# A change to a kernel

A Trainium2 kernel in raw Bass. Each change is traced through the code before it is run; then its result is given, and at the end why.

## The inputs

From the reference program:

~~~python
D_MODEL = 1024
BATCH = 1
SEQ = 2048
DEPTH = 1
DEC_BATCH = 1
DEC_SEQ = 512
PAST_LEN = 128
MIX_WIDTH = D_MODEL
RET_WIDTH = MIX_WIDTH // 2
RET_HEADS = 4
RET_DK = RET_WIDTH // RET_HEADS
RET_DV = RET_WIDTH // RET_HEADS
RET_CHUNK = 128
MLA_HEADS = 8
MLA_D_NOPE = 64
MLA_D_ROPE = 32
MLA_D_V = (MIX_WIDTH - RET_WIDTH) // MLA_HEADS
MLA_Q_LORA = D_MODEL // 4
MLA_KV_LORA = D_MODEL // 8
MLA_BLOCK_Q = 128
N_EXPERTS = 16
EXPERT_FF = D_MODEL
EC_CAPACITY_FACTOR = 2
ROPE_BASE = 10000.0
LN_EPS = 1e-5
RMS_EPS = 1e-6
DN_ALPHA = (2.0 * DEPTH) ** 0.25
DN_BETA = (8.0 * DEPTH) ** -0.25
IN_COLS = 4 * RET_WIDTH + MLA_Q_LORA + MLA_KV_LORA + MLA_D_ROPE
kernel_name = "hymba_retnet_mla_ec_moe_encoder"
_drawn_inputs = setup_inputs
def setup_inputs(seed: int = 0) -> dict:
    key = jax.random.key(seed)
    ks = jax.random.split(key, 24)
    f32 = jnp.float32
    nrm = lambda k, shape, scale: jax.random.normal(k, shape, f32) * scale
    decay_base = jnp.asarray(np.log(2.0 ** (5 + np.arange(RET_HEADS)) - 1.0), f32)
    return {
        "x_prompt": nrm(ks[0], (BATCH, SEQ, D_MODEL), 1.0),
        "x_sample": nrm(ks[1], (DEC_BATCH, DEC_SEQ, D_MODEL), 1.0),
        "w_in": nrm(ks[2], (DEPTH, D_MODEL, IN_COLS), D_MODEL ** -0.5),
        "ret_decay_fwd": decay_base[None] + nrm(ks[3], (DEPTH, RET_HEADS), 0.1),
        "ret_decay_bwd": decay_base[None] + nrm(ks[4], (DEPTH, RET_HEADS), 0.1),
        "ret_gn_w": 1.0 + nrm(ks[5], (DEPTH, RET_WIDTH), 0.01),
        "mla_q_norm_w": 1.0 + nrm(ks[6], (DEPTH, MLA_Q_LORA), 0.01),
        "mla_w_uq": nrm(ks[7], (DEPTH, MLA_Q_LORA, MLA_HEADS * (MLA_D_NOPE + MLA_D_ROPE)), MLA_Q_LORA ** -0.5),
        "mla_kv_norm_w": 1.0 + nrm(ks[8], (DEPTH, MLA_KV_LORA), 0.01),
        "mla_w_ukv": nrm(ks[9], (DEPTH, MLA_KV_LORA, MLA_HEADS * (MLA_D_NOPE + MLA_D_V)), MLA_KV_LORA ** -0.5),
        "mla_out_norm_w": 1.0 + nrm(ks[10], (DEPTH, MLA_HEADS * MLA_D_V), 0.01),
        "w_out": nrm(ks[11], (DEPTH, MIX_WIDTH, D_MODEL), MIX_WIDTH ** -0.5 * DN_BETA),
        "ln1_w": 1.0 + nrm(ks[12], (DEPTH, D_MODEL), 0.01),
        "ln1_b": nrm(ks[13], (DEPTH, D_MODEL), 0.01),
        "w_router": nrm(ks[14], (DEPTH, D_MODEL, N_EXPERTS), D_MODEL ** -0.5),
        "w_gate": nrm(ks[15], (DEPTH, N_EXPERTS, D_MODEL, EXPERT_FF), D_MODEL ** -0.5),
        "w_up": nrm(ks[16], (DEPTH, N_EXPERTS, D_MODEL, EXPERT_FF), D_MODEL ** -0.5),
        "w_down": nrm(ks[17], (DEPTH, N_EXPERTS, EXPERT_FF, D_MODEL), EXPERT_FF ** -0.5 * DN_BETA),
        "ln2_w": 1.0 + nrm(ks[18], (DEPTH, D_MODEL), 0.01),
        "ln2_b": nrm(ks[19], (DEPTH, D_MODEL), 0.01),
    }
def setup_inputs(seed=0):
    import zlib
    import numpy as np
    out = dict(_drawn_inputs(seed))
    spreads = {}
    factors = {'ret_gn_w': 8.0,
     'mla_q_norm_w': 8.0,
     'mla_kv_norm_w': 7.296,
     'mla_out_norm_w': 8.0,
     'ln1_w': 4.835,
     'ln1_b': 5.082,
     'ln2_w': 5.783,
     'ln2_b': 5.681}
    for name, (base, spread) in spreads.items():
        noise = np.random.default_rng([zlib.crc32(name.encode()), seed]).standard_normal(out[name].shape)
        drawn = base * np.exp(spread * noise) if base else spread * noise
        out[name] = __import__('jax').numpy.asarray(drawn.astype(out[name].dtype))
    for name, factor in factors.items():
        out[name] = (out[name] * factor).astype(out[name].dtype)
    return out
~~~

## The kernel

This version passes the check below. Parts that the changes do not touch are left out, as marked.

~~~python
from contextlib import ExitStack
import concourse.bass as bass
from concourse import mybir
F32 = mybir.dt.float32
F32R = mybir.dt.float32r
BF16 = mybir.dt.bfloat16
F16 = mybir.dt.float16
I32 = mybir.dt.int32
ALU = mybir.AluOpType
ACT = mybir.ActivationFunctionType
AX = mybir.AxisListType.X
P = 128
D = 1024
DK = D // P
SEQ_P, SEQ_S = 2048, 512
T = SEQ_P + SEQ_S
NT = T // P
# ... lines 18 to 20 left out
QL, KVL, KR = 256, 128, 32
LAT = QL + KVL + KR
MH, MN, MV = 8, 64, 64
# ... lines 24 to 28 left out
MSCALE = float(MN + KR) ** -0.5
# ... lines 30 to 35 left out
def wait_from_one(eng, sem, n):
    if isinstance(n, int) and n <= 0:
        return
    eng.wait_ge(sem, n)
def wait_apart(eng, sem, n, passed):
    eng.wait_ge(sem, n).then_inc(passed, 1)
# ... lines 42 to 53 left out
class Core:
# ... lines 55 to 58 left out
    def sem(self, name):
        self.counted.append(self.nc.alloc_semaphore(name))
        return self.counted[-1]
# ... lines 62 to 66 left out
    def free_ended(self, still_waited):
        ended = self.ended + [sem for sem in self.lasting if sem not in still_waited]
        self.lasting = [sem for sem in self.lasting if sem in still_waited]
# ... lines 70 to 86 left out
def split_weights(c, ph, name, src, hi, lo, width, n_stage=2):
    stage = [c.shared[:, width * b:width * (b + 1)] for b in range(n_stage)]
    loaded = [c.sem(f"{name}_loaded{b}") for b in range(n_stage)]
    hi_made, lo_made = c.sem(name + "_hi_made"), c.sem(name + "_lo_made")
    rows = src.rearrange("(k p) n -> k p n", p=P)
    def load(sp, first, past):
        for k in range(first, past):
            wait_from_one(sp, lo_made, k - n_stage + 1)
            sp.dma_start(stage[k % n_stage], rows[k]).then_inc(loaded[k % n_stage], 16)
# ... lines 96 to 104 left out
    return load, make_hi, make_lo, hi_made, lo_made
# ... lines 106 to 108 left out
def retention_forward_phase(c):
# ... lines 110 to 112 left out
    with ExitStack() as ph:
# ... lines 114 to 119 left out
        ident_in, const_in, decays_in = (c.sem(n) for n in ("ident_in", "const_in", "decays_in"))
        ln_steps, log_steps, exps, tables = (c.sem(n) for n in ("ln_steps", "log_steps", "exp_steps", "tables"))
# ... lines 122 to 139 left out
        x_in = [c.sem(f"a_x_in{b}") for b in range(2)]
        rt_in = [c.sem(f"a_rt_in{b}") for b in range(2)]
        rec_out = c.rec_out = [c.lasting_sem(f"a_rec_out{b}") for b in range(2)]
        xT_out = [c.sem(f"a_xT_out{b}") for b in range(2)]
        early_in = c.sem("a_early_in")
# ... lines 145 to 147 left out
        s = {n: c.sem("a_" + n) for n in names}
# ... lines 149 to 168 left out
        with nc.Block(no_gpsimd_drain=True) as block:
# ... lines 170 to 211 left out
            def _(pe):
                def turn(t, b, arrived):
                    pe.wait_ge(x_in[b], arrived)
# ... lines 215 to 220 left out
                def project(t, b, g, bank, done, bank_read):
                    if not isinstance(t, int) or t >= 2:
                        pe.wait_ge(bank_read, t)
                    for k in range(DK):
                        cols = slice(g * RW, (g + 1) * RW)
# ... lines 226 to 279 left out
                def project_first():
                    cols = [slice(g * RW, (g + 1) * RW) for g in range(3)]
# ... lines 282 to 459 left out
def retention_backward_phase(c, latents):
# ... lines 461 to 464 left out
    big = c.big = c.w_then_q.enter_context(nc.sbuf_tensor("w_then_q", [P, DK * W], F32R))
# ... lines 466 to 468 left out
    d["kn"] = nc.dram_tensor("kn", (2, MH * MN, T), F32, kind="Internal").ap()
    d["kr"] = nc.dram_tensor("kr", (2, KR, T), F32, kind="Internal").ap()
    d["qn"] = nc.dram_tensor("qn", (2, MH * MN, T), F32, kind="Internal").ap()
    d["qr"] = nc.dram_tensor("qr", (2, MH * KR, T), F32, kind="Internal").ap()
    d["v"] = nc.dram_tensor("v", (2, NT, P, MH * MV), F32, kind="Internal").ap()
    with ExitStack() as ph:
# ... lines 475 to 483 left out
        rt = [sb(f"rope_kr{b}", [P, 2, KR]) for b in range(4)]
# ... lines 485 to 490 left out
        kr_rot, kr_rot2 = sb("kr_rot", [P, KR]), sb("kr_rot2", [P, KR])
# ... lines 492 to 496 left out
        kr = [sb(f"kr_pair{b}", [KR, 2, P], F32R) for b in range(2)]
# ... lines 498 to 510 left out
        pair = [cq_hi[:, :, 2 * D:T], cq_lo[:, :, 2 * D:T], pair2[:]]
# ... lines 512 to 515 left out
        turned1 = krT[:, 2 * D:T]
# ... lines 517 to 524 left out
        x_in = [c.sem(f"b_x_in{b}") for b in range(2)]
        rt_in = [c.sem(f"b_rt_in{b}") for b in range(4)]
        rec_in = [c.sem(f"b_rec_in{b}") for b in range(2)]
        ret_out = [c.lasting_sem(f"b_ret_out{b}") for b in range(2)]
        raw_in = [c.sem(f"b_raw_in{b}") for b in range(6)]
        kr_out = [c.lasting_sem(f"b_kr_out{b}") for b in range(2)]
        cos_sin_in = [c.sem(f"b_cos_sin_in{b}") for b in range(2)]
# ... lines 532 to 538 left out
        s = {n: c.sem("b_" + n) for n in names}
# ... lines 540 to 544 left out
        at_block = lambda u: slice((3 - u % 4) * P, (4 - u % 4) * P)
# ... lines 546 to 554 left out
        def uq_parts(k, dst):
# ... lines 556 to 558 left out
            for g in range(2):
                hh = h + g
                parts.append((src[:, g, :, 0:MN], dst[:, :, hh * MN:(hh + 1) * MN]))
                for a in range(2):
                    at = 512 + 256 * a + KR * hh
                    parts.append((src[:, g, :, MN + KR * a:MN + KR * (a + 1)], dst[:, :, at:at + KR]))
# ... lines 565 to 590 left out
        with nc.Block(no_gpsimd_drain=True) as block:
            @block.sync
            def _(sp):
# ... lines 594 to 614 left out
                def load_cos_sin(i):
# ... lines 616 to 618 left out
                    cols = slice((NB - 1 - i) * 512, (NB - i) * 512)
                    for a in range(2):
                        for g in range(4):
                            sp.dma_start(cos_sin[b][KR * g:KR * (g + 1), a, :], d["rope_qT"][KR * a:KR * (a + 1), cols]
                                         ).then_inc(cos_sin_in[b], 16)
                def store_pair(u, what):
                    i, step = preps(u)
                    tb = NB - 1 - i
                    cols = slice(tb * 512, (tb + 1) * 512)
# ... lines 628 to 630 left out
                    elif what == "R":
                        dst = d["qr"][:, P * (step // 2):P * (step // 2 + 1), cols].rearrange("a p n -> p a n")
                    else:
                        dst = d["kn" if what == "K" else "qn"][:, P * step:P * (step + 1), cols].rearrange(
# ... lines 635 to 683 left out
            def _(g):
# ... lines 685 to 688 left out
                k_hi, q_hi = cq_hi[:, 1, :], big[:, 0:T]
                KQ, first = MN + KR, slice(0, 512)
                g.dma_start(k_hi[0:MN, :].bitcast(F32), d["kn"][0, 0:MN, :]).then_inc(c.head0_in, 16)
                g.dma_start(k_hi[MN:KQ, :].bitcast(F32), d["kr"][0]).then_inc(c.head0_in, 16)
                wait_stored(g, NT + 1, "Q")
                g.dma_start(q_hi[0:MN, first].bitcast(F32), d["qn"][0, 0:MN, first]).then_inc(c.head0_in, 16)
                wait_stored(g, NT + 2, "R")
                g.dma_start(q_hi[MN:KQ, first].bitcast(F32), d["qr"][0, 0:KR, first]).then_inc(c.head0_in, 16)
            @block.tensor
            def _(pe):
# ... lines 699 to 712 left out
                def prepare(u, what):
# ... lines 714 to 723 left out
                    if what == "V":
# ... lines 725 to 727 left out
                        cols = slice(step * P, (step + 1) * P)
                        ins = mm3(pe, out, (ckv_ring[b][0][:, cols], ckv_ring[b][1][:, cols]), wv, True, True)
                    elif what == "K":
                        cols = slice(step * P, (step + 1) * P)
                        ins = mm3(pe, out, (wk[0][:, cols], wk[1][:, cols]), ckv_ring[b], True, True)
                    else:
                        at = step * P if what == "Q" else 512 + (step % 2) * 256 + (step // 2) * P
                        cols = slice(at, at + P)
# ... lines 736 to 749 left out
                for u in range(LAST):
# ... lines 751 to 770 left out
                    if before:
# ... lines 772 to 777 left out
                        pe.transpose(ps[0:KR, 5, 3 * P:4 * P], lat[1 - b][:, 3 * P:LAT], c.ident
# ... lines 779 to 791 left out
            def _(a):
# ... lines 793 to 816 left out
                for u in range(LAST):
# ... lines 818 to 828 left out
                    if before:
# ... lines 830 to 842 left out
                        a.activation(kr[1 - b][:, 0, :], ps[0:KR, 5, 3 * P:4 * P], ACT.Copy
# ... lines 844 to 864 left out
            def _(v):
# ... lines 866 to 893 left out
                for u in range(LAST):
# ... lines 895 to 925 left out
                    if before:
# ... lines 927 to 936 left out
                        v.tensor_tensor(kr[1 - b][:, 1, :], ps[0:KR, 5, 3 * P:4 * P], kr[1 - b][:, 0, :].bitcast(F32),
# ... lines 938 to 940 left out
                    if now:
# ... lines 942 to 955 left out
                        half = KR // 2
# ... lines 957 to 990 left out
                        else:
                            wait_from_one(v, s["rope_summed"], n)
                            v.tensor_tensor(turned2[:], ps[:, prep_bank(item_no[u, what]), :], cos_sin[i % 2][:, 1, :],
                                            ALU.mult).then_inc(s["rope_turned"], 1)
                            v.wait_ge(s["rope_turned"], u - PREP0 + 1)
                            v.tensor_tensor(turned1, turned1, turned2[:], ALU.add).then_inc(s["rope_summed"], 1)
                            m = pair_no[u, what]
                            v.wait_ge(s["pair_hi_made"], m + 1)
                            v.tensor_tensor(pair[home[m]][:, 1, :], turned1, pair[home[m]][:, 0, :].bitcast(F32), ALU.subtract
                                            ).then_inc(s["pair_lo_made"], 1)
NB = T // 512
SLOTS = 4 * 8 + 2
UNITS = 4 * 8 + 2
BLOCK_OF = [j // 8 for j in range(SLOTS)]
PREP_MISC = 2 * NB + 3 + 1
def key_tile(j):
    return 2 * (j % 8) if j < 32 else NTP + 2 * (j - 32)
def head_plan():
    units = [[] for _ in range(SLOTS)]
    misc = [[] for _ in range(SLOTS)]
    def place(start, todo):
        for n, u in enumerate(todo):
            extra = len(todo) - 6
            units[start + (n // 2 if n < 2 * extra else n - extra)].append(u)
    place(0, [(False, 1, r) for r in range(8)])
    place(8, [(False, 2, r) for r in range(8)])
    place(16, [(False, 3, r) for r in range(8)] + [(False, 4, r) for r in range(2)])
    place(24, [(True, 0, r) for r in range(8)])
    for n, j in enumerate((1, 2, 3, 4, 5)):
        misc[j].append(("K", True, n))
    misc[6].append(("row", False, 1))
    misc[9].append(("out", False, 0))
    for n, j in enumerate((10, 11, 12, 13, 15)):
        misc[j].append(("Q", True, n))
    misc[14].append(("row", False, 2))
    misc[17].append(("out", False, 1))
    for n, j in enumerate((18, 19, 20)):
        misc[j].append(("V", True, n))
    misc[22].append(("row", False, 3))
    misc[24].append(("row", False, 4))
    misc[25].append(("out", False, 2))
    misc[30].append(("row", True, 0))
    misc[33].append(("out", False, 3))
    return units, misc
def attention_phase(c, latents):
    nc, d = c.nc, c.d
    ps = c.psum
    c.clear_semaphores()
    KQ = MN + KR
    AHEAD = 14
    LATE = 2
    FIRST = AHEAD - LATE
    FIRST_ROW_AT = 10
    TOTAL = MH * SLOTS
    d["max_row"] = nc.dram_tensor("max_row", (2, 512), F32, kind="Internal").ap()
    starts = [(h * SLOTS + 8 * qb, h, qb) for h in range(MH) for qb in range(NB)]
    with ExitStack() as ph:
        sb = lambda n, s, dt=F32: ph.enter_context(nc.sbuf_tensor(n, s, dt))
        big = c.big
        qT = [(big[:, 0:T], big[:, T:2 * T]), (sb("qT_hi1", [P, T], F32R)[:], sb("qT_lo1", [P, T], F32R)[:])]
        kT = [(latents[0][:, 1 - b, :], latents[1][:, 1 - b, :]) for b in range(2)]
        VW = 2 * MV + 2
        vals = [(sb(f"v_lo_hi{b}", [P, NT, VW], F32R), sb(f"gap_v{b}", [P, 24]))[0] for b in range(2)]
        wide = lambda at: at.rearrange("p (z n) -> p z n", z=2)
        added = [wide(latents[4][:, D * b:D * (b + 1)]) for b in range(2)]
        added_up = [latents[4][:, 2 * D:T], sb("added_up1", [P, 512])[:]]
        ones = sb("ones_col", [P, 64])
        p_hi, p_lo = ([wide(latents[2 + a][:, D * b:D * (b + 1)]) for b in range(2)]
                      + [wide(big[:, 2 * T + a * D:2 * T + (a + 1) * D]), sb(f"p_{n}3", [P, 2, 512], F32R)[:]]
                      for a, n in enumerate(("hi", "lo")))
        pieces = [[sb(f"added_piece{k}{b}", [P, 512], BF16) for k in range(3)] for b in range(2)]
        ones_bf = sb("ones_bf", [P, 2], BF16)
        o_a = [sb(f"o_a{b}", [P, 512]) for b in range(2)]
        o_b = [sb(f"o_b{b}", [MV + 1, 512]) for b in range(2)]
        small = sb("small_part", [P, 4])
        o = [sb(f"o_sb{b}", [P, 4, MV]) for b in range(2)]
        mx, den = sb("mx", [P, 8]), sb("den", [P, 4])
        mx4 = [sb(f"mx4_{b}", [P, 4], F32R) for b in range(2)]
        hi_in = [c.sem(f"m_hi_in{b}") for b in range(2)]
        lo_in = [c.sem(f"m_lo_in{b}") for b in range(2)]
        v_in = [c.sem(f"m_v_in{b}") for b in range(2)]
        o_out = c.o_out = [c.lasting_sem(f"m_o_out{b}") for b in range(2)]
        c.o_stores = 16 * (NB * MH) // 2
        rest_in, ahead_in = c.sem("m_rest_in"), c.sem("m_ahead_in")
        AHEAD_LOADS = {SLOTS * (n // 2 + 1) + 22 + 2 * (n % 2): n for n in range(DK)}
        FIRST_CAT = SLOTS * (MH - 1) + 20
        names = ("constant_rows scored hi_made raw_made lo_made mixed unit_scored unit_reduced mx4_made "
                 "o_taken out_turned half_taken small_taken sums_made den_made half_added o_summed o_made p_added p_added_up "
                 "first_made rest_made second_made third_made ones_set first_row_turned first_row_taken").split()
        s = {n: c.sem("m_" + n) for n in names}
        row_out = [c.sem(f"m_row_out{b}") for b in range(2)]
        row_in = [c.sem(f"m_row_in{b}") for b in range(2)]
        NBH = NB * MH
        def block_no(g):
            return (g // SLOTS) * NB + BLOCK_OF[g % SLOTS]
        row_slot = {min(g0 + (7 if qb < 4 else 1), TOTAL - 1) - AHEAD + 1: n for n, (g0, h, qb) in enumerate(starts)}
        last_of = [g0 + (7 if qb < 4 else 1) for g0, h, qb in starts]
        WHOLE = NBH - 2
        turn_at = [g + (2 if n >= WHOLE else 6 if n % NB < 3 else 7) for n, g in enumerate(last_of)]
        turn_slot = {g: n for n, g in enumerate(turn_at)}
        out_slot = {g + 1: n for n, g in enumerate(turn_at)}
        first_slot = {g + 2: n for n, g in enumerate(last_of) if n < WHOLE}
        second_slot = {g + (4 if n % NB < 3 else 5): n for n, g in enumerate(last_of) if n < WHOLE}
        adds_before, n_adds = [], 0
        for g0, h, qb in starts:
            adds_before.append(n_adds)
            n_adds += 7 if qb < 4 else 1
        def wait_p_free(eng, g):
            if g >= 4:
                n = block_no(g - 4)
                eng.wait_ge(s["mixed"], g - 3)
                eng.wait_ge(s["p_added"], adds_before[n] + max(g - 4 - starts[n][0], 1))
        def unit_bank(n):
            return (5, 0, 2)[n % 3] if n < FIRST else 5
        c.free_ended(c.stores_waited_later + c.o_out)
        with nc.Block(no_gpsimd_drain=True) as block:
            @block.sync
            def _(sp):
                def load(h, i):
                    b, w = h % 2, i // 3 if i < 6 else i - 6
                    rows, rot, heads = slice(MN * h, MN * (h + 1)), slice(KR * h, KR * (h + 1)), slice(MV * h, MV * (h + 1))
                    arrived = (hi_in, lo_in)[w][b]
                    if i in (0, 3):
                        sp.dma_start(kT[b][w][0:MN, :].bitcast(F32), d["kn"][w, rows, :]).then_inc(arrived, 16)
                    elif i in (1, 4):
                        sp.dma_start(qT[b][w][0:MN, :].bitcast(F32), d["qn"][w, rows, :]).then_inc(arrived, 16)
                    elif i in (2, 5):
                        sp.dma_start(qT[b][w][MN:KQ, :].bitcast(F32), d["qr"][w, rot, :]).then_inc(arrived, 16)
                    else:
                        sp.dma_start(vals[b][:, :, MV * (1 - w):MV * (2 - w)].bitcast(F32),
                                     d["v"][w, :, :, heads].rearrange("t p e -> p t e")).then_inc(v_in[b], 16)
                def load_shared(b, w):
                    sp.dma_start(kT[b][w][MN:KQ, :].bitcast(F32), d["kr"][w]).then_inc((hi_in, lo_in)[w][b], 16)
                def turn_row(n):
                    _, h, qb = starts[n]
                    dst = qT[h % 2][0][KQ:KQ + 1, 512 * qb:512 * (qb + 1)].bitcast(F32).rearrange("o (q p) -> o q p", q=4)
                    by_tile = d["max_row"][n % 2].rearrange("(p q) -> q p", q=4).unsqueeze(0)
                    sp.wait_ge(s["mx4_made"], n + 1)
                    sp.dma_start(d["max_row"][n % 2].rearrange("(p q) -> p q", q=4), mx4[n % 2][:].bitcast(F32)
                                 ).then_inc(row_out[n % 2], 16)
                    sp.wait_ge(row_out[n % 2], 16 * ((n + 1) // 2))
                    sp.dma_start(dst, by_tile, allow_slow_non_contiguous=True).then_inc(row_in[n % 2], 16)
                def store_out(n):
                    g0, h, qb = starts[n]
# ... lines 1135 to 1147 stand in the diff
                        if row_slot[g] > 0:
                            turn_row(row_slot[g])
                        else:
# ... lines 1151 to 1156 stand in the diff
                        store_out(out_slot[g])
                    if g in AHEAD_LOADS:
                        k = AHEAD_LOADS[g]
                        sp.dma_start(wo_raw(c, k), d["w_out"][k * P:(k + 1) * P, :]).then_inc(ahead_in, 16)
                    if g == FIRST_CAT:
                        sp.dma_start(feature_weights(c), d["feature_w"]).then_inc(ahead_in, 16)
                        sp.dma_start(first_cat(c)[:, 0:RW], d["ret"][0]).then_inc(ahead_in, 16)
                        for b in range(2):
                            sp.wait_ge(o_out[b], 16 * sum(1 for n in range(NBH) if n % 2 == b and turn_at[n] + 1 <= g))
                        sp.dma_start(first_cat(c)[:, RW:D], d["o"][0].rearrange("p h e -> p (h e)")
                                     ).then_inc(ahead_in, 16)
                    if g >= SLOTS and j == 3 and h < MH - 1:
                        sp.wait_ge(s["scored"], h * SLOTS)
                        sp.wait_ge(s["mixed"], h * SLOTS)
                    if g >= 0 and h < MH - 1 and j % 2 == 1 and 3 <= j < 19:
                        load(h + 1, (j - 3) // 2)
                sp.wait_ge(ahead_in, 16 * (DK + 3))
            def arrivals(h):
                return 64 + (h // 2) * 48
            @block.tensor
            def _(pe):
                def unit(n):
                    h, j = n // SLOTS, n % SLOTS
                    b, qb, r = h % 2, BLOCK_OF[j], j % 8
                    if n == 0:
                        pe.wait_ge(c.head0_in, 64)
                    elif j == 0:
                        pe.wait_ge(hi_in[b], arrivals(h) - (64 if b == 0 else 0))
                    if n == 8:
                        pe.wait_ge(rest_in, 32)
                    wait_from_one(pe, s["unit_reduced"], n if n >= FIRST else n - 2)
                    wait_from_one(pe, s["o_summed"], sum(1 for g in turn_slot if g + AHEAD <= n))
                    for z in range(2):
                        if qb < 4:
                            qt, kb = 4 * qb + r // 2, 2 * (r % 2) + z
                        else:
                            qt, kb = NTP + 2 * r + z, 4
                        ins = pe.matmul(ps[:, unit_bank(n) + z, :], qT[b][0][0:KQ, qt * P:(qt + 1) * P],
                                        kT[b][0][0:KQ, kb * 512:(kb + 1) * 512], start=True, stop=True)
                    ins.then_inc(s["unit_scored"], 1)
                def turn_first_row():
                    pe.wait_ge(s["mx4_made"], 1)
                    for q in range(4):
                        ins = pe.matmul(ps[0:1, 7, q * P:(q + 1) * P], mx4[0][:, q:q + 1].bitcast(F32), c.ident,
                                        start=True, stop=True)
                    ins.then_inc(s["first_row_turned"], 1)
                def score(g, half):
                    h, j = g // SLOTS, g % SLOTS
                    b, qb = h % 2, BLOCK_OF[j]
                    if half == 0:
                        if j % 8 == 0:
                            n = block_no(g)
                            if n == 0:
                                pe.wait_ge(s["first_row_taken"], 1)
                            else:
                                pe.wait_ge(row_in[n % 2], 16 * ((n + 1) // 2))
                        if j == 0:
                            pe.wait_ge(lo_in[b], arrivals(h))
                            if h < 2:
# ... lines 1216 to 1221 stand in the diff
                    ins = mm3(pe, ps[:, 2 * (g % 2) + half, :], (kT[b][0][0:KQ + 1, rows], kT[b][1][0:KQ + 1, rows]),
                              (qT[b][0][0:KQ + 1, q_cols], qT[b][1][0:KQ + 1, q_cols]), True, True)
                    if half == 1:
                        ins.then_inc(s["scored"], 1)
                def mix(g):
                    h, j = g // SLOTS, g % SLOTS
                    b = h % 2
                    first, last = j % 8 == 0, j in (7, 15, 23, 31, 33)
                    if j == 0:
                        pe.wait_ge(v_in[b], 32 * (h // 2 + 1))
                        pe.wait_ge(s["constant_rows"], 1 + 4 * (b + 1))
                    if first:
                        wait_from_one(pe, s["o_taken"], block_no(g))
                    pe.wait_ge(s["lo_made"], g + 1)
                    for z in range(2):
                        pe.matmul(ps[0:MV + 1, 7, :], vals[b][:, key_tile(j) + z, MV:2 * MV + 1], p_lo[g % 4][:, z, :],
                                  start=first and z == 0, stop=last and z == 1)
                    for z in range(2):
                        ins = pe.matmul(ps[:, 4, :], vals[b][:, key_tile(j) + z, 0:2 * MV], p_hi[g % 4][:, z, :],
                                        start=first and z == 0, stop=last and z == 1)
                    ins.then_inc(s["mixed"], 1)
                def turn_out(n, units):
                    pe.wait_ge(s["unit_reduced"], units)
                    pe.wait_ge(s["o_taken"], n + 1)
                    wait_from_one(pe, s["o_summed"], n)
                    for q in range(4):
                        pe.transpose(ps[:, 5, q * P:(q + 1) * P], o_a[n % 2][:, q * P:(q + 1) * P], c.ident)
                    for q in range(4):
                        pe.transpose(ps[:, 6, q * (MV + 1):(q + 1) * (MV + 1)], o_b[n % 2][:, q * P:(q + 1) * P],
                                     c.const[0:MV + 1, C_ID:C_ID + MV + 1])
                    if n < WHOLE:
                        pe.wait_ge(s["third_made"], n + 1)
                        pe.wait_ge(s["ones_set"], 1)
                    else:
                        pe.wait_ge(s["p_added_up"], n + 1)
                    for q in range(4):
                        at = 4 * (MV + 1) + 2 * q
                        if n < WHOLE:
                            for k in range(3):
                                ins = pe.matmul(ps[:, 6, at:at + 1], pieces[n % 2][k][:, q * P:(q + 1) * P], ones_bf[:, 0:1],
                                                start=k == 0, stop=k == 2)
                        else:
                            ins = pe.matmul(ps[:, 6, at:at + 1], added_up[n % 2][:, q * P:(q + 1) * P], ones[:, 0:1],
                                            start=True, stop=True)
                    ins.then_inc(s["out_turned"], 1)
                for g in range(-AHEAD, TOTAL + 3):
                    if 0 <= g + LATE < TOTAL:
                        score(g + LATE, 0)
                    if g in turn_slot:
                        turn_out(turn_slot[g], min(g + AHEAD, TOTAL))
                    if 0 <= g + LATE < TOTAL:
                        score(g + LATE, 1)
                    if g + AHEAD == FIRST_ROW_AT:
                        turn_first_row()
                    if g + AHEAD < TOTAL and g not in turn_slot:
                        unit(g + AHEAD)
                    if 0 <= g < TOTAL:
                        mix(g)
                    if g + AHEAD < TOTAL and g in turn_slot:
                        unit(g + AHEAD)
            @block.scalar
            def _(a):
                def exponentials(g):
                    a.wait_ge(s["scored"], g + 1)
                    src = ps[:, 2 * (g % 2):2 * (g % 2) + 2, :]
                    wait_p_free(a, g)
                    a.activation(p_hi[g % 4], src, ACT.Exp, scale=MSCALE).then_inc(s["hi_made"], 1)
                    a.wait_ge(s["hi_made"], g + 1)
                    a.activation(src, src, ACT.Exp, scale=MSCALE).then_inc(s["raw_made"], 1)
                def take_out(n):
                    a.wait_ge(s["mixed"], last_of[n] + 1)
                    wait_from_one(a, s["out_turned"], n - 1)
                    a.activation(o_b[n % 2][:], ps[0:MV + 1, 7, :], ACT.Copy)
                    a.activation(o_a[n % 2][:], ps[:, 4, :], ACT.Copy).then_inc(s["o_taken"], 1)
                def take_first(n):
                    a.wait_ge(s["p_added_up"], n + 1)
                    wait_from_one(a, s["out_turned"], n - 1)
                    a.activation(pieces[n % 2][0][:], added_up[n % 2][:], ACT.Copy).then_inc(s["first_made"], 1)
                def take_second(n):
                    a.wait_ge(s["rest_made"], n + 1)
# ... lines 1302 to 1309 left out
                a.activation(qT[0][0][KQ:KQ + 1, 0:512], ps[0:1, 7, :], ACT.Copy).then_inc(s["first_row_taken"], 1)
# ... lines 1311 to 1322 left out
            def _(g):
                parts = [(ones[:, 0:2], 1.0)]
                for b in range(2):
                    parts += [(kT[b][0][KQ:KQ + 1, :], -1.0), (kT[b][1][KQ:KQ + 1, :], 0.0), (qT[b][1][KQ:KQ + 1, :], 0.0),
# ... lines 1327 to 1428 left out
def output_phase(c, aff):
    nc, d, ps = c.nc, c.d, c.psum
    with ExitStack() as ph:
# ... lines 1432 to 1459 left out
        cat_in = [c.sem(f"o_cat_in{b}") for b in range(2)]
        x_in = [c.sem(f"o_x_in{b}") for b in range(2)]
# ... lines 1462 to 1468 left out
        s = {n: c.sem("o_" + n) for n in names}
# ... lines 1470 to 1487 left out
        with nc.Block(no_gpsimd_drain=True) as block:
# ... lines 1489 to 1520 left out
            def _(pe):
# ... lines 1522 to 1536 left out
                def project(u, b, half, ks=range(DK)):
                    wait_from_one(pe, s["resid_made"], u - 1)
                    cols = slice(half * 512, (half + 1) * 512)
# ... lines 1540 to 1595 left out
                def project_first():
                    pe.wait_ge(s["lo_a_made"], 1)
                    for k in range(DK):
# ... lines 1599 to 1601 left out
                        for half in range(2):
                            cols = slice(half * 512, (half + 1) * 512)
# ... lines 1604 to 1628 left out
            def _(a):
                def scale(u, b, arrived):
                    wait_from_one(a, cat_in[b], arrived)
# ... lines 1632 to 1718 left out
            def _(v):
# ... lines 1720 to 1744 left out
                def add_last(half, projected, done):
                    b, cols = LAST % 2, slice(512 * half, 512 * (half + 1))
# ... lines 1747 to 1828 left out
                before, after = (slice(0, LAST), slice(LAST, NT))
# ... lines 1830 to 1857 left out
                def weigh_first(half, turned, weighted_done, hi_done, lo_done):
                    ks = slice(4 * half, 4 * half + 4)
# ... lines 1860 to 1880 left out
def moe_phase(c, slot_no, vals):
# ... lines 1882 to 1898 left out
    groups = [(0, slice(0, NTP), slice(0, NTP)), (1, slice(NTP, NT), slice(NTP + 1, NT + 1))]
    with ExitStack() as ph:
# ... lines 1901 to 1966 left out
        x_in = [c.sem(f"f_x_in{b}") for b in range(len(buffers))]
        stored = [c.sem(f"f_stored{b}") for b in range(len(buffers))]
        again_in = [c.sem(f"f_again_in{b}") for b in range(3)]
        xg_in = [c.sem(f"f_xg_in{b}") for b in range(3)]
        raw_in = [c.sem(f"e_raw_in{r}") for r in range(4)]
# ... lines 1972 to 1976 left out
        s = {n: c.sem("e_" + n) for n in names}
# ... lines 1978 to 2002 left out
        with nc.Block(no_gpsimd_drain=True) as block:
# ... lines 2004 to 2076 left out
            def _(g):
# ... lines 2078 to 2135 left out
                for at in (0, 32):
                    rows = slice(at, at + 32)
# ... lines 2138 to 2151 left out
            def _(pe):
# ... lines 2153 to 2209 left out
                def gate_up(e, step):
                    pe.wait_ge(s["lo_made"], e * CHUNKS + (2 * step + 2))
                    for ff in range(2):
# ... lines 2213 to 2217 left out
                        for which, done in ((0, "gate_scored"), (1, "up_scored")):
                            n = 2 * step + which
                            hi, lo = shaped(w_hi[n % 4][:], n), shaped(w_lo[n % 4][:], n)
                            cols = slice(ff * P, (ff + 1) * P)
# ... lines 2222 to 2229 left out
                def down(e, half, more):
# ... lines 2231 to 2233 left out
                    for st, n in ST:
                        for f in range(NF):
# ... lines 2236 to 2239 left out
                            rows = slice(st * P, st * P + n)
                            if st < 2:
                                lo_rows = slice(LO + st * P, LO + st * P + n)
# ... lines 2243 to 2273 left out
            def _(a):
# ... lines 2275 to 2296 left out
                def take_y(e, half, st, n):
# ... lines 2298 to 2305 left out
                    cols = slice(512 * half, 512 * (half + 1))
# ... lines 2307 to 2420 left out
            def _(v):
# ... lines 2422 to 2442 left out
                def take_lists(e):
# ... lines 2444 to 2448 left out
                    for rows, sts in ((slice(0, P), slice(0, 2)), (slice(0, CAP_S), slice(2, 3))):
# ... lines 2450 to 2454 left out
                    for rows, sts in ((slice(0, P), slice(0, 2)), (slice(0, CAP_S), slice(2, 3))):
                        ins = v.tensor_tensor(gate_next[rows, sts], part[rows, sts], listed[rows, sts, 2], ALU.add)
                    ins.then_inc(s["next_made"], 1)
                def keep_lists(e):
# ... lines 2459 to 2461 left out
                    for rows, sts in ((slice(0, P), slice(0, 2)), (slice(0, CAP_S), slice(2, 3))):
# ... lines 2463 to 2472 left out
                def add_halves(e, half):
                    cols = slice(512 * half, 512 * (half + 1))
# ... lines 2475 to 2517 left out
                def add_rows(half, st, n):
                    cols = slice(512 * half, 512 * (half + 1))
# ... lines 2520 to 2592 left out
                def lo_piece(i):
                    n, at = i * PIECE // CH, i * PIECE % CH
                    cols = slice(at, at + PIECE)
# ... lines 2596 to 2705 left out
def build(nc, shapes, phases=99):
# ... lines 2707 to 2709 left out
    d["out"] = nc.dram_tensor("out", (T, D), F32, kind="ExternalOutput").ap()
    d["ret"] = nc.dram_tensor("ret", (NT, P, RW), F32, kind="Internal").ap()
    d["o"] = nc.dram_tensor("o", (NT, P, MH, MV), F32, kind="Internal").ap()
    d["x1"] = nc.dram_tensor("x1", (T, D), F32, kind="Internal").ap()
    d["acc"] = nc.dram_tensor("acc", (T, D), F32, kind="Internal").ap()
    d["rec"] = nc.dram_tensor("rec", (NT, P, 3 * RW), F32, kind="Internal").ap()
    c = Core(nc, d)
    with ExitStack() as ctx:
# ... lines 2718 to 2720 left out
        if phases >= 2:
            c.clear_semaphores()
            kv_side = ctx.enter_context(ExitStack())
            lat = [kv_side.enter_context(nc.sbuf_tensor(n, sh, dt)) for n, sh, dt in (
                ("cq_hi", [P, 2, T], F32R), ("cq_lo", [P, 2, T], F32R), ("ckv_hi", [P, T], F32R),
                ("ckv_lo", [P, T], F32R), ("krT", [P, T], F32))]
# ... lines 2727 to 2742 left out
def constants():
# ... lines 2744 to 2767 left out
    cos, sin = angles(KR)
    rope_kr = np.concatenate([cos, cos, -sin, sin], 1).astype(np.float32)
    rope_qT = np.ascontiguousarray(rope_kr.T)
    return {"consts": c, "rope_tok": rope_tok, "rope_kr": rope_kr, "rope_qT": rope_qT}
def lay_out(x_prompt, x_sample, w_in, ret_decay_fwd, ret_decay_bwd, ret_gn_w, mla_q_norm_w, mla_w_uq,
# ... lines 2773 to 2776 left out
    wq = a(mla_w_uq)[0].reshape(2, P, MH, MN + KR).transpose(2, 1, 0, 3)
    wq = np.concatenate([wq, wq[..., MN + KR // 2:], wq[..., MN:MN + KR // 2]], -1)
    out = {
        "x": np.concatenate([a(x_prompt)[0], a(x_sample)[0]]),
        "w_in": a(w_in)[0], "ret_decay_fwd": a(ret_decay_fwd)[0], "ret_decay_bwd": a(ret_decay_bwd)[0],
        "feature_w": np.concatenate([a(ret_gn_w)[0], a(mla_out_norm_w)[0]]).reshape(DK, P).T,
        "latent_w": np.concatenate([a(mla_q_norm_w)[0], a(mla_kv_norm_w)[0]]).reshape(3, P).T, "w_uq": a(wq),
# ... lines 2784 to 2798 left out
~~~

## The check

Each version is built for the chip and then run in the instruction-level simulator with its race detector on. The run must end, and the outputs must be finite and agree with the reference within bounds. A version can fail by a data race, a semaphore race, a deadlock, NaN or inf, wrong values, a read of memory that it has not written, or a refusal by the build. The simulator fills memory that was never written with NaN and refuses most reads of bytes that still belong to an earlier tile. The race detector takes semaphore waits and drains, with what follows from them, as order. Queue order serves between TensorE's matmuls and transposes, except in the row-tile case below; on another engine it does not order a compute instruction's write after an earlier compute instruction's read, whatever the distance. It also counts as data races, when nothing orders them, two engines on one PSUM bank and 32-partition quadrant, reads included; two matmuls from different row tiles of one tiling mode into one bank and quadrant; and two Pool instructions in which different Q7 cores both read or both write the same 16 partitions, the cores being counted from each operand's start partition. A wait on an engine's compute instruction covers its earlier compute instructions. Most reads of SBUF or PSUM bytes last written under another tensor's name are refused, padding included.

## Change 1, to the kernel above

~~~diff
--- before.py
+++ after.py
@@ -1135,13 +1135,13 @@
                     sp.wait_ge(s["o_made"], n + 1)
                     sp.dma_start(d["o"][4 * qb:4 * qb + 4, :, h, :].rearrange("t p e -> p t e"), o[n % 2][:]
                                  ).then_inc(o_out[n % 2], 16)
-                def load_queries(cols, arrived):
-                    sp.dma_start(qT[0][0][0:MN, cols].bitcast(F32), d["qn"][0, 0:MN, cols]).then_inc(arrived, 16)
-                    sp.dma_start(qT[0][0][MN:KQ, cols].bitcast(F32), d["qr"][0, 0:KR, cols]).then_inc(arrived, 16)
-                load_queries(slice(512, T), rest_in)
+                def load_queries(cols, arrived, w):
+                    sp.dma_start(qT[0][w][0:MN, cols].bitcast(F32), d["qn"][w, 0:MN, cols]).then_inc(arrived, 16)
+                    sp.dma_start(qT[0][w][MN:KQ, cols].bitcast(F32), d["qr"][w, 0:KR, cols]).then_inc(arrived, 16)
+                load_queries(slice(512, T), rest_in, 0)
                 load_shared(0, 1)
-                for i in range(3, 6):
-                    load(0, i)
+                load(0, 3)
+                load_queries(slice(0, 512), lo_in[0], 1)
                 for g in range(-AHEAD, TOTAL + 3):
                     h, j = g // SLOTS, g % SLOTS
                     if g in row_slot:
@@ -1151,6 +1151,7 @@
                             c.wait_all_stored(sp)
                             for i in range(6, 8):
                                 load(0, i)
+                            load_queries(slice(512, T), rest_in, 1)
                             for w in range(2):
                                 load_shared(1, w)
                     if g in out_slot:
@@ -1216,6 +1217,8 @@
                                 pe.wait_ge(s["constant_rows"], 1 + 4 * (h + 1))
                             if h == 0:
                                 pe.wait_ge(s["unit_reduced"], FIRST)
+                        if g == 8:
+                            pe.wait_ge(rest_in, 64)
                         wait_from_one(pe, s["lo_made"], g - 1)
                     q_cols = slice(512 * qb, 512 * (qb + 1))
                     rows = slice((key_tile(j) + half) * P, (key_tile(j) + half + 1) * P)
~~~

### Trace

1. The diff, hunk by hunk.
 - Hunk 1, definition: `load_queries` gains `w` and addresses `qT[0][w]`, `d["qn"][w]`, `d["qr"][w]`.
 - Hunk 1, calls: the high halves of columns 512:T still count on `rest_in`. `load(0, 3)` stays, `load(0, 4)` and `load(0, 5)` go, and `load_queries(slice(0, 512), lo_in[0], 1)` replaces them.
 - Hunk 2: in the `else` branch of `row_slot[g]`, `load_queries(slice(512, T), rest_in, 1)` adds two DMAs counted on `rest_in`.
 - Hunk 3: `score` gains `pe.wait_ge(rest_in, 64)` at `g == 8`, within `half == 0`.

2. Shapes and bounds. T is 2560 and KQ is 96. For w = 1 the destination `qT[0][1]` is `big[:, T:2 * T]`, rows 0:64 and 64:96, columns 0:512 and 512:2560. The sources `d["qn"][1, 0:64, cols]` and `d["qr"][1, 0:32, cols]` lie within (2, 512, 2560) and (2, 256, 2560). Both sides are F32 after the bitcast. The two pieces together cover exactly what `load(0, 4)` and `load(0, 5)` covered, and row 96 is untouched. No space is added.

3. Does the count on `lo_in[0]` still reach its target? For head 0 it gets 16 from `load_shared(0, 1)`, 16 from `load(0, 3)` and 32 from the two query DMAs, so 64. The wait is `pe.wait_ge(lo_in[b], arrivals(h))` with `arrivals(0)` = 64 + 0 = 64. Head 2 adds 48 through `load(2, 3..5)` and waits for 112. Those DMAs are issued only after SP waits `scored >= 34`, which follows the wait for 64. This count closes in total and in order.

4. Are the low queries in place before each score reads them? Slots g = 0 to 7 have `qb` = 0 and `q_cols` = 0:512, covered by `lo_in[0]` at 64. Slot g = 8 has `qb` = 1 and columns 512:1024, and the new wait for 64 stands before its first matmul, since `score(8, 0)` comes before `score(8, 1)`. Slots 9 to 33 follow on the same engine. `unit` reads only `qT[b][0]`, the high part. With a final total of 64 on `rest_in`, a wait for 64 means all four DMAs have landed. That access closes.

5. Can the wait for 64 block for ever? The second pair is issued in the `else` branch. The key of n = 0 in `row_slot` is min(0 + 7, 271) - 14 + 1 = -6. So SP reaches it on the loop trip g = -6, after `c.wait_all_stored(sp)`. That wait stood before the `load(0, 6)` loads already and depends on the earlier phase's stores. PE needs `v_in` from those same loads at `mix(0)`. Nothing in the branch needs score 8, so no cycle appears.

6. Is the reuse of `qT[0][1]` by head 2 ordered against the late DMAs? `load(2, 4)` comes when h = 1, after SP waits `scored >= 34`. PE reached that count only after passing the wait for 64 at g = 8. So the late writes come before head 2's writes, and the reads of head 0 too. This closes on the `sp.wait_ge(s["scored"], h * SLOTS)` line.

7. Sources in DRAM. The new column split of the first loads is a subset of the old reads at the same place in SP's program, and the late pair comes after `wait_all_stored`, which is later than before. The body of `wait_all_stored` is left out, but no read has moved earlier.

8. The other wait on `rest_in` is in `unit`: `if n == 8: pe.wait_ge(rest_in, 32)`. It guards `qT[0][0][0:KQ, qt * P:...]`, where for n = 8, `qb` = 1 and `r` = 0 give `qt` = 4, columns 512:640 of the high part. Before the change `rest_in` got exactly 32 in all, so 32 meant both DMAs had landed. Now the total is 64.

9. Is the second pair held back until PE has passed the wait for 32? SP runs, in order: the first `rest_in` pair, `load_shared(0, 1)`, `load(0, 3)`, the two `lo_in[0]` DMAs, trips g = -14 to -7 without a DMA (the smallest key in `row_slot` is -6; `out_slot` and `AHEAD_LOADS` are later), then at g = -6 `wait_all_stored`, `load(0, 6)`, `load(0, 7)` and the new pair. The branch, printed whole, waits for neither `rest_in` nor anything PE signals after unit 8. PE calls `unit(g + AHEAD)` = `unit(8)` on its own trip g = -6, after `unit_reduced` reaches 6. Hence all four DMAs can be in flight while PE stands at the wait for 32.

10. Does order on the SP queue save it? The Trainium skill's page "DMA: Bandwidth & Descriptors" says a DMA's +16 is made of single increments from engines that finish independently, that completion is not FIFO per issuing engine, and that when DMAs in flight share a semaphore a later one's increments can fill an earlier one's count. An example: 16 from the qn high DMA, 8 from the qr high DMA, 8 from the low pair, sum 32, while part of the qr rows 64:96 has not landed. The wait passes for `unit(8)` on incomplete data.

11. Could `wait_all_stored` order it indirectly? It concerns stores of the previous phase, while the first `rest_in` pair is issued in this phase on SP with no printed wait after it. A wait on store semaphores does not cover these loads. The neighbouring code keeps the pattern apart elsewhere: `row_in[n % 2]` has two members, and `turn_row(n + 2)` waits for `mx4_made`; `ahead_in` is waited for only at its full total. So the suspicion stays open and becomes the finding.

12. Weighing. Addresses, byte coverage, `lo_in` counts, head 2's reuse and progress all close. The fault is `pe.wait_ge(rest_in, 32)`, which increments of two unordered DMA pairs can now meet. It holds by structure on any schedule, and the detector should report it at the semaphore. The same gap leaves `unit(8)`'s read of the high queries unordered with their DMA write, a data race as the consequence. The forecast is a semaphore race, with a data race as second possibility.

Verdict before the run: it fails with a semaphore race (chance of passing: 6 in 100).

### Result

The version failed with a semaphore race.

~~~text
SemaphoreRace: PE (I-6076) waits for semaphore $218 m_rest_in >= 32, which can be met by SP (I-5709) (incremented it to 16), SP (I-5710) (incremented it to 32) and also by SP (I-5729) (incremented it to 48), SP (I-5730) (incremented it to 64): on hardware the wait may pass after either.
~~~

## Trying a fix

Steps 8 to 10 found it: PE's `m_rest_in >= 32` is `unit(8)`'s wait; I-5709/I-5710 are the high pair, I-5729/I-5730 hunk 2's low pair. The low pair must be issued after that wait; `unit_scored` at 9 proves it passed, without another semaphore.

~~~diff
--- before.py
+++ after.py
@@ -1152,4 +1152,5 @@
                             for i in range(6, 8):
                                 load(0, i)
+                            sp.wait_ge(s["unit_scored"], 9)
                             load_queries(slice(512, T), rest_in, 1)
                             for w in range(2):
~~~

The ninth `unit_scored` increment follows PE's wait for 32, so the low pair's increments now come after it; the wait for 64 still counts all four. The new risk is a deadlock on SP: `unit(8)` needs the high queries, already issued, and `unit_reduced` at 6, whose Vector code is left out but likely needs nothing later from SP. Scores and mixes start on later PE trips. No count or space changes, so a pass is likely. Chance of passing: 90 in 100.

The patched version passed the check.

The run confirms the repair in simulation; the patched version was not run on a chip. It cures the fault: the late increments now follow the earlier wait. The forecast guessed that left-out Vector code needs nothing later from SP; the run ended without a deadlock, as forecast. Given up is SP's freedom to issue the low pair, and the `load_shared(1, w)` calls behind it, before unit 8 is scored. No other printed place needs mending. The try's sentence that the low pair must be issued after PE's wait is too strict: it would also have been safe with SP itself waiting for `rest_in` at 32 first, since the late increments would then follow the increments that PE's wait counts.

## Why change 1 failed

The rule is in the message, a wait that different increments can meet, and in the Trainium skill's page "DMA: Bandwidth & Descriptors": DMAs in flight on one semaphore can fill each other's count. In the passing kernel the wait was at the semaphore's full total, which only the two guarded loads could supply. A chip could be harmed too: `unit(8)` could read high query columns 512:640 before they land. No chip run shows it.

The trace in hindsight. The verdict was right, and by the right cause. Steps 8 and 10 decided it, with step 9's order of SP's DMAs.

One step is false. Step 9 says that PE calls `unit(8)` and stands at the wait for 32 "after `unit_reduced` reaches 6". In `unit` the `rest_in` wait comes before `wait_from_one(pe, s["unit_reduced"], ...)`; only 5, from `unit(7)`, is required by then. The finding does not depend on it.

Steps 9 and 11 reasoned about `wait_all_stored`, whose body is left out; the message bears out that it does not separate the two pairs. The data race named in step 12 was not reported separately, and the patched version passed without one.

To carry over. When added DMAs count on a semaphore that already has a wait, check every earlier threshold on it: each must still be reachable only by the DMAs it guards, or something must hold the new ones back until that wait has passed or until the DMAs that it counts have landed.
